# A change to a kernel

A Trainium2 kernel in Tile for eight cores. Each change is traced through the code before it is run; then its result is given, and at the end why.

## The inputs

From the reference program:

~~~python
D_MODEL = 1024
BATCH = 1
SEQ = 512
DEPTH = 2
N_META = 16
CHUNK = 128
PAD = CHUNK - N_META
EPS = 1e-6
SSD_HEADS = 16
SSD_HEAD_DIM = 64
SSD_D_INNER = SSD_HEADS * SSD_HEAD_DIM
SSD_GROUPS = 2
SSD_HEADS_PER_GROUP = SSD_HEADS // SSD_GROUPS
SSD_STATE = 128
SSD_CONV = 4
SSD_CONV_CH = SSD_D_INNER + 2 * SSD_GROUPS * SSD_STATE
MLA_HEADS = 16
MLA_NOPE = 64
MLA_ROPE = 32
MLA_V = 64
MLA_Q_RANK = 384
MLA_KV_RANK = 256
ROPE_BASE = 10000.0
IN_SPLITS = (SSD_D_INNER, SSD_CONV_CH, SSD_HEADS, MLA_Q_RANK, MLA_KV_RANK, MLA_ROPE)
D_IN = sum(IN_SPLITS)
AB_WIDTH = SSD_D_INNER + MLA_HEADS * MLA_V
LRU_WIDTH = 1280
LRU_BLOCKS = 10
LRU_BLOCK = LRU_WIDTH // LRU_BLOCKS
LRU_CONV = 4
LRU_C = 8.0
D_FF = 4 * D_MODEL
N_EVEN = (DEPTH + 1) // 2
N_ODD = DEPTH // 2
kernel_name = 'hybrid_ssd_mla_rglru_sandwich_meta'
~~~

The reference program's inputs, by name, type and shape, before any split over the cores:

~~~text
x: bfloat16 [1, 512, 1024]
meta_tokens: bfloat16 [16, 1024]
mix_pre_g: bfloat16 [2, 1024]
mix_post_g: bfloat16 [2, 1024]
mlp_pre_g: bfloat16 [2, 1024]
mlp_post_g: bfloat16 [2, 1024]
w_up: bfloat16 [2, 1024, 4096]
w_down: bfloat16 [2, 4096, 1024]
w_in: bfloat16 [1, 1024, 3248]
ssd_conv_w: bfloat16 [1, 4, 1536]
ssd_conv_b: bfloat16 [1, 1536]
ssd_dt_bias: bfloat16 [1, 16]
ssd_a_log: bfloat16 [1, 16]
ssd_d: bfloat16 [1, 16]
ssd_norm_g: bfloat16 [1, 1024]
mla_q_norm_g: bfloat16 [1, 384]
mla_w_q_up: bfloat16 [1, 384, 1536]
mla_kv_norm_g: bfloat16 [1, 256]
mla_w_kv_up: bfloat16 [1, 256, 2048]
w_out_ab: bfloat16 [1, 2048, 1024]
rg_w_x: bfloat16 [1, 1024, 1280]
rg_w_y: bfloat16 [1, 1024, 1280]
rg_conv_w: bfloat16 [1, 4, 1280]
rg_conv_b: bfloat16 [1, 1280]
rg_w_a: bfloat16 [1, 10, 128, 128]
rg_b_a: bfloat16 [1, 1280]
rg_w_i: bfloat16 [1, 10, 128, 128]
rg_b_i: bfloat16 [1, 1280]
rg_lambda: bfloat16 [1, 1280]
rg_w_out: bfloat16 [1, 1280, 1024]
~~~

## The kernel

This version passes the check below. Parts that the changes do not touch are left out, as marked.

~~~python
import numpy as np
import ml_dtypes
from concourse import mybir
import concourse.bass as bass
F32 = mybir.dt.float32
BF = mybir.dt.bfloat16
AF = mybir.ActivationFunctionType
ALU = mybir.AluOpType
AX = mybir.AxisListType
G8 = [list(range(8))]
EPS = 1e-6
ALL = ("core_a", "core_b", "hbm")
NEG = -1e30
def input_shard_spec():
    return {
        "w_up": (None, None, ALL),
        "w_down": (None, ALL, None),
        "mla_w_q_up": (None, None, ALL),
        "mla_w_kv_up": (None, None, ALL),
        "ssd_norm_g": (None, ALL),
        "ssd_dt_bias": (None, ALL),
        "ssd_a_log": (None, ALL),
        "ssd_d": (None, ALL),
    }
# ... lines 25 to 36 left out
        sg = -1.0 if j < 16 else 1.0
# ... lines 38 to 81 left out
def kernel(tc, ins, outs):
# ... lines 83 to 92 left out
    TE, V, S, GP, SY = nc.tensor, nc.vector, nc.scalar, nc.gpsimd, nc.sync
    NT = [272, 256]
    NN = [34, 32]
    BASE = [0, 272]
    CH = [[(0, 16), (16, 128), (144, 128)], [(0, 128), (128, 128)]]
    from contextlib import ExitStack
    with ExitStack() as es:
        wp = es.enter_context(tc.sbuf_pool(name="wp", bufs=1))
        xp = es.enter_context(tc.sbuf_pool(name="xp", bufs=1))
        kp = es.enter_context(tc.sbuf_pool(name="kp", bufs=2))
        pp = es.enter_context(tc.psum_pool(name="pp", bufs=1))
        banks = [pp.tile([128, 512], F32, name=f"bk{i}", bufs=1) for i in range(8)]
        slots = {"mm": [banks[i][:, :] for i in range(6)],
                 "ss": [banks[7][:, 128 * i:128 * i + 128] for i in range(4)]}
# ... lines 107 to 109 left out
        def ps(tag, dt=F32):
            fr = slot_free[tag]
            i = min((f, i) for i, f in enumerate(fr) if f is not None)[1]
            fr[i] = None
            t = slots[tag][i]
            t = t.bitcast(BF) if dt == BF else t[:, :]
            owner_of[id(t)] = (tag, i, t)
            return t
        def free(t):
            tag, i, _ = owner_of.pop(id(t))
            slot_free[tag][i] = now[0]
        def slot_time(tag):
            return min((f for f in slot_free[tag] if f is not None), default=None)
        T = {}
        HOP = 0.15
        LAT = {"P": 0.2, "A": 0.17, "V": 0.15, "G": 0.6}
        def rq(eng):
            def f(dur, *deps, ps=None, st=None):
                return (eng, dur, deps, ps, st)
            return f
        rP, rA, rV, rG = rq("P"), rq("A"), rq("V"), rq("G")
        def key(k):
            return ("K", k)
        efree = {"P": 0.0, "A": 0.0, "V": 0.0, "G": 0.0}
        actset = ["natural_log_exp_and_others"]
        LNEXP = "natural_log_exp_and_others"
        GELU = "gelu_apprx_tanh_and_others"
        tasks = []
        def spawn(gen, prio=0.0):
            t = {"g": gen, "prio": prio, "req": None}
            tasks.append(t)
            advance(t, None)
        def advance(t, val):
            try:
                t["req"] = t["g"].send(val)
            except StopIteration:
                t["req"] = None
                tasks.remove(t)
        def warm(gap):
            n = int(WARM * gap / 0.066)
            for _ in range(n // 4):
                TE.matmul(banks[6][:, :], lhsT=junk[:, 0:128], rhs=junk[:], start=True, stop=True)
            for _ in range(n % 4):
                TE.matmul(banks[6][:, 0:128], lhsT=junk[:, 0:128], rhs=junk[:, 0:128], start=True, stop=True)
        WARM = 0.9
# ... lines 155 to 194 left out
        def rcopy(dv, da, *deps):
            return rV(dv, *deps) if max((efree["V"],) + deps) + dv <= max((efree["A"],) + deps) + da else rA(da, *deps)
        def do_copy(rqst, dst, src):
            if rqst[0] == "V":
                return V.tensor_copy(dst, src)
            return act(dst, src, AF.Identity)
        SILU = "silu_and_others"
# ... lines 202 to 204 left out
        xr = xp.tile([82, 1024], BF, name="xr", tag="fo")
        x = ins["x"]
        offA = nc.s_assert_within(SY.snap(34 * pid - 16 * ((pid + 7) // 8)), 0, 222, skip_runtime_bounds_check_because="34*pid-16 for pid>0, 0 for pid 0")
        sel = wp.tile([82, 66], BF, name="sel")
        P0 = wp.tile([16, 128], BF, name="P0")
        P1 = wp.tile([114, 128], BF, name="P1")
        P2 = wp.tile([80, 128], BF, name="P2")
        cb = wp.tile([128, 7 * 128], BF, name="cb")
        psel = wp.tile([128, 88], BF, name="psel")
        sp2 = wp.tile([2, 3], BF, name="sp2")
        sm = wp.tile([2, 388], F32, name="sm")
        cf = wp.tile([128, 384], F32, name="cf")
# ... lines 217 to 235 left out
        ones_t = wp.tile([128, 128], BF, name="ones")
        V.memset(ones_t[:], 1.0)
        ones = ones_t[:]
        junk = wp.tile([128, 512], BF, name="junk")
        V.memset(junk[:], 0.0)
        nones_t = wp.tile([128, 128], BF, name="nones")
# ... lines 242 to 254 left out
        def wload(o, i, depth=2):
# ... lines 256 to 262 left out
            if after is not None:
                tc.add_manual_dep(d.ins, after.ins.name,
# ... lines 265 to 267 left out
        def kload(name, cols, w=128, tag=None):
            t = wp.tile([128, 8, w], BF, name=name, tag=tag or name)
            wload(t[:], win[0, :, cols].rearrange("(k p) f -> p k f", p=128), 6)
            return t
# ... lines 272 to 275 left out
        w_B = wp.tile([128, 8, 128], BF, name="w_B", tag="win1")
        w_C = wp.tile([128, 8, 128], BF, name="w_C", tag="win2")
        w_xs = wp.tile([128, 8, 128], BF, name="w_xs", tag="win0")
        w_z = wp.tile([128, 8, 128], BF, name="w_z", tag="win3")
        qraw = wp.tile([128, 3, 192], BF, name="qraw")
        kvraw = wp.tile([128, 2, 2, 128], BF, name="kvraw")
        tq = wp.tile([128, 528], F32, name="tq")
        kct = wp.tile([128, 2, 528], F32, name="kct")
        V.memset(kct[0:96], 0.0)
        wo = wp.tile([128, 2, 1024], BF, name="wo")
        wm = [wp.tile([128, 8192], BF, name=f"wm{l}", tag=f"wm{l}") for l in range(2)]
        wup = [w[:, 0:4096].rearrange("p (k f) -> p k f", k=8) for w in wm]
        wdn = [w[:, 4096:8192].rearrange("p (k f) -> p k f", k=4) for w in wm]
        rga = wp.tile([128, 2, 128], BF, name="rga")
        rgi = wp.tile([128, 2, 128], BF, name="rgi")
        rgo = wp.tile([128, 2, 1024], BF, name="rgo")
        rgx, rgy = [], []
        coff = {k: SY.snap(v) for k, v in dict(B=2048 + grp, C=2304 + grp, xs=1024 + p128, wo1=1024 + p128, blk=8 + pid % 2).items()}
        def win_load(t, cols):
            wload(t[:], win[0, :, cols].rearrange("(k p) f -> p k f", p=128), 4)
        def load_mlp(l):
            us = ins["w_up"][l].rearrange("(k p) f -> p k f", p=128)
            ds_ = ins["w_down"][l].rearrange("(k p) f -> p k f", p=128)
            for k in range(0, 8, 4):
                wload(wup[l][:, k:k + 4], us[:, k:k + 4])
            for k in range(0, 4, 2):
                wload(wdn[l][:, k:k + 2], ds_[:, k:k + 2])
        def first_loads():
            win_load(w_B, bass.ds(coff["B"], 128))
            win_load(w_C, bass.ds(coff["C"], 128))
        def second_loads():
# ... lines 307 to 316 left out
            SY.dma_start(out=P2[0:40, :], in_=rgp)
            for j, nm in enumerate(("rg_conv_b", "rg_b_a", "rg_b_i", "rg_lambda")):
                SY.dma_start(out=P2[40 + 10 * j:50 + 10 * j, :], in_=ins[nm].rearrange("l (a p) -> (l a) p", p=128))
        def rg_loads():
            blkid = (pid, coff["blk"])
            for b in range(2):
                rgx.append(wp.tile([128, 8, 128], BF, name=f"rgx{b}", tag=f"win{b}"))
                rgy.append(wp.tile([128, 8, 128], BF, name=f"rgy{b}", tag=f"win{2 + b}"))
            for b, off in enumerate((p128, blk2)):
                wload(rgx[b][:], ins["rg_w_x"][0, :, bass.ds(off, 128)].rearrange("(k p) f -> p k f", p=128))
                wload(rgy[b][:], ins["rg_w_y"][0, :, bass.ds(off, 128)].rearrange("(k p) f -> p k f", p=128))
                wload(rga[:, b, :], ins["rg_w_a"][0, bass.ds(blkid[b], 1), :, :].rearrange("o p f -> (o p) f"))
                wload(rgi[:, b, :], ins["rg_w_i"][0, bass.ds(blkid[b], 1), :, :].rearrange("o p f -> (o p) f"))
                wload(rgo[:, b, :], ins["rg_w_out"][0, bass.ds(off, 128), :])
            load_mlp(1)
        def allgather(dst, src, stream, pattern="R p f -> S p R f"):
            with tc.collective(replica_groups=G8, shared_outs=[dst], sems=1, stream=stream) as cc:
                (recv,) = cc.sems
                inc = cc.remote_dma_broadcast_einops(dst, src, remote_sem=recv, repeat=pattern)
                cc.wait_inc(recv, inc, acquire=[dst])
        def reducescatter(dst, src, stream):
            with tc.collective(replica_groups=G8, shared_outs=[dst], shared_ins=[src], sems=1, stream=stream) as cc:
                (recv,) = cc.sems
                inc = cc.remote_dma_broadcast_einops(dst, src, remote_sem=recv, reduce="R p S f -> S p f", op=ALU.add)
                cc.wait_inc(recv, inc, acquire=[dst], acquire_for_writing=[src])
        cst = wp.tile([128, 4], F32, name="cst")
        V.memset(cst[:, 0:1], EPS)
        V.memset(cst[:, 1:2], float(-0.5 * np.log(96.0)))
        V.memset(cst[:, 2:3], float(np.log(0.5)))
        eps_c, lsc_c, lhalf_c = cst[:, 0:1], cst[:, 1:2], cst[:, 2:3]
        one2 = wp.tile([2, 128], F32, name="one2")
        V.memset(one2[:], 1.0)
        ones8 = wp.tile([8, 128], F32, name="ones8")
        V.memset(ones8[:], 1.0)
        hl = wp.tile([128, 2], F32, name="hl")
        V.memset(hl[:], 0.0)
        par0 = wp.tile([128, 16], F32, name="par0")
        par = wp.tile([128, 88], F32, name="par")
        wq = wp.tile([128, 3, 2, 128], BF, name="wq")
        wk = wp.tile([128, 2, 2, 128], BF, name="wk")
        V.memset(wk[:], 0.0)
        wv = wp.tile([128, 2, 2, 64], BF, name="wv")
        dg = wp.tile([128, 3, 4, 128], BF, name="dg")
        rdg = wp.tile([128, 2, 4, 128], BF, name="rdg")
        kT = wp.tile([128, 2, 528], BF, name="kT")
        VB = []
        for c in range(5):
            t = wp.tile([128, 256], BF, name=f"VB{c}")
# ... lines 365 to 367 left out
        for s in range(2):
            for c in range(len(CH[s])):
                t = wp.tile([128, 256], BF, name=f"xdtp{s}{c}")
                V.memset(t[:, 64:128], 0.0)
                xdtp[s].append(t)
        prevp = wp.tile([128, 256], BF, name="prevp")
        V.memset(prevp[:, 64:128], 0.0)
        prevf = wp.tile([128, 2, 64], F32, name="prevf")
        def heads(t, L):
            return t[0:L, :].rearrange("p (h f) -> p h f", h=2)[:, :, 0:64]
        def padded(t, L, h):
            return t[0:L, 64 * h:64 * h + 128]
        halo = [wp.tile([128, 3, 3 + NT[s]], BF, name=f"cv{s}") for s in range(2)]
        V.memset(halo[0][:, :, 0:3], 0.0)
        rhalo = [wp.tile([128, 2, 3 + NT[s]], BF, name=f"rcv{s}") for s in range(2)]
        V.memset(rhalo[0][:, :, 0:3], 0.0)
        s2f = wp.tile([2, 4], F32, name="s2f")
        ea2 = wp.tile([2, 4], F32, name="ea2")
        abc = wp.tile([128, 2], F32, name="abc")
        dcol = wp.tile([128, 1], F32, name="dcol")
        lamc = wp.tile([128, 6, 2], F32, name="lamc")
        cl = wp.tile([128, 2, 2], F32, name="cl")
        hb = wp.tile([128, 2, 2], F32, name="hb")
        hT = [wp.tile([128, 8, NN[s]], F32, name=f"hT{s}") for s in range(2)]
        GAIN = {"mix_pre_g": (par0, 0), "mix_post_g": (par, 0), "mlp_pre_g": (par, 16), "mlp_post_g": (par, 32)}
        def gain(k, layer, n):
            t, c = GAIN[k]
            c += 8 * layer
            return t[:, c:c + 8].unsqueeze(2).to_broadcast([128, 8, n])
        def cwc(i, t):
            c = 48 + 5 * i + t
            return par[:, c:c + 1]
        def cbc(i):
            return cwc(i, 4)
        ng_c = par[:, 63:64]
        qg_c = [par[:, 64 + k:65 + k] for k in range(3)]
        kg_c = [par[:, 67 + k:68 + k] for k in range(2)]
        def rgc(b, j):
            c = 72 + 8 * b + j
            return par[:, c:c + 1]
        ST = [dict(), dict()]
        def prep():
# ... lines 410 to 416 left out
            t = yield rP(0.2, 11.0, ps="mm")
            p = ps("mm")
            TE.matmul(p[:, 0:72], lhsT=P1[:], rhs=psel[0:114, 0:72], start=True, stop=True)
            t = yield rV(0.15, t)
            V.tensor_copy(par[:, 0:72], p[:, 0:72])
            free(p)
            T["par"] = t
            t1 = yield rV(0.1, 11.0)
            V.tensor_copy(s2f[:, 0:3], sp2[:])
            t2 = yield rA(0.2, t1, st=LNEXP)
            act(ea2[:, 0:1], s2f[:, 1:2], AF.Exp)
            t2 = yield rV(0.1, t2)
            V.tensor_scalar(ea2[:, 1:2], ea2[:, 0:1], -1.0, None, ALU.mult)
# ... lines 430 to 464 left out
        def prep_rg():
# ... lines 466 to 473 left out
            t = yield rV(0.1, t)
            V.tensor_copy(par[:, 72:88], p[:, 0:16])
            free(p)
            for b in range(2):
                for t_ in range(4):
                    yield rV(0.1, t)
                    V.tensor_scalar(rdg[:, b, t_], ident, rgc(b, t_), None, ALU.mult)
            for b in range(2):
                t1 = yield rV(0.1, t)
                V.tensor_copy(lamc[:, 0, b:b + 1], rgc(b, 7))
                t1 = yield rV(0.1, t)
                V.tensor_scalar(hb[:, 0, b:b + 1], rgc(b, 5), 0.5, None, ALU.mult)
                t1 = yield rV(0.1, t)
                V.tensor_scalar(hb[:, 1, b:b + 1], rgc(b, 6), 0.5, None, ALU.mult)
            t1 = yield rV(0.1, t1)
            V.tensor_scalar(lamc[:, 1], lamc[:, 0], -1.0, None, ALU.mult)
            t1 = yield rV(0.1, t1)
            V.tensor_tensor(lamc[:, 2], lamc[:, 0], lamc[:, 1], ALU.min)
            t1 = yield rA(0.2, t1, st=LNEXP)
            act(lamc[:, 3], lamc[:, 2], AF.Exp)
            t1 = yield rA(0.2, t1, st=LNEXP)
            act(lamc[:, 3], lamc[:, 3], AF.Ln, bias=1.0)
            t1 = yield rV(0.1, t1)
            V.scalar_tensor_tensor(lamc[:, 4], lamc[:, 1], 0.0, lamc[:, 3], ALU.max, ALU.add)
            t1 = yield rV(0.1, t1)
            V.tensor_scalar(cl[:, 0], lamc[:, 4], -8.0, None, ALU.mult)
            t1 = yield rV(0.1, t1)
            V.tensor_scalar(cl[:, 1], lamc[:, 4], -4.0, None, ALU.mult)
            T["rgp"] = t1
        def rms_g(src, s, t):
            n = NN[s]
            t = yield rA(0.3, t)
            sq = kp.tile([128, 8, 34], BF, name="osq", tag=f"osq{s}", bufs=1)
            act(sq[:, :, 0:n], src, AF.Square)
            t = yield rP(0.5, t, ps="mm")
            sp = ps("mm")
            for d in range(8):
                TE.matmul(sp[:, 0:n], lhsT=ones, rhs=sq[:, d, 0:n], start=(d == 0), stop=(d == 7))
            t = yield rA(0.2, t, st=LNEXP)
            ln = kp.tile([128, 34], F32, name="oln", tag=f"oln{s}", bufs=1)
            act(ln[:, 0:n], sp[:, 0:n], AF.Ln, scale=1.0 / 1024, bias=eps_c)
            free(sp)
            t = yield rA(0.2, t, st=LNEXP)
            r = kp.tile([128, 34], F32, name="or", tag=f"or{s}", bufs=1)
            act(r[:, 0:n], ln[:, 0:n], AF.Exp, scale=-0.5)
            return t, r[:, None, 0:n].to_broadcast([128, 8, n])
        evs = {}
        def send_norm(s, k, layer, t):
            n = NN[s]
            t1 = yield rV(0.35, t)
            hg = kp.tile([128, 8, 34], F32, name="ohg", tag=f"og{s}", bufs=1)
            V.tensor_tensor(hg[:, :, 0:n], hT[s][:], gain(k, layer, n), ALU.mult)
            t2, r = yield from rms_g(hT[s][:], s, t)
            t = yield rV(0.35, t1, t2)
            hn = xp.tile([128, 8, n], BF, name=f"hn{s}", tag=f"hn{s}", bufs=2)
# ... lines 529 to 532 left out
            if s == 1 and not T.get("started1"):
                T["started1"] = 0.0
                t1 = yield key("lat0s")
                t = max(t, t1)
            t = yield rG(2.0, t)
            ev = xp.tile([128, 8, 8, n], BF, name=f"ev{s}", tag=f"ev{s}", bufs=1)
            allgather(ev[:].rearrange("p r a b -> p r (a b)"), hn[:].rearrange("p a b -> p (a b)"), f"m{s}")
            evs[s] = ev
            return t
        def owner(s, msend, post, layer, t):
            n = NN[s]
            t = yield rG(3.3, t)
            mr = xp.tile([128, 8, n], BF, name=f"mr{s}", tag=f"mr{s}", bufs=2)
            reducescatter(mr[:].rearrange("p a b -> p (a b)"), msend[:].rearrange("p r a b -> p r (a b)"), f"m{s}")
            t1 = yield rV(0.3, t)
            mg = kp.tile([128, 8, 34], F32, name="omg", tag=f"og{s}", bufs=1)
            V.tensor_tensor(mg[:, :, 0:n], mr[:], gain(post, layer, n), ALU.mult)
            t2, r = yield from rms_g(mr[:], s, t)
            t = yield rV(0.35, t1, t2)
            V.tensor_tensor(mg[:, :, 0:n], mg[:, :, 0:n], r, ALU.mult)
            t = yield rV(0.35, t)
            V.tensor_tensor(hT[s][:], hT[s][:], mg[:, :, 0:n], ALU.add)
            return t
        def init(s):
            n = NN[s]
# ... lines 558 to 568 left out
        def proj(s, w, ev, p):
            for k in range(8):
                TE.matmul(p[:, 0:NT[s]], lhsT=w[:, k, :], rhs=ev[:, :, k, :], start=(k == 0), stop=(k == 7))
        PJ = 1.2
        def lat_task(s, t_ev):
# ... lines 574 to 579 left out
            lsend = xp.tile([128, N], BF, name=f"ls{s}")
# ... lines 581 to 585 left out
            lat = xp.tile([128, 8, N], BF, name=f"lat{s}", tag=f"lat{s}")
# ... lines 587 to 592 left out
        def dt_task(s, t_ev):
# ... lines 594 to 600 left out
            rw = xp.tile([2, N], F32, name=f"rw{s}")
# ... lines 602 to 605 left out
            xp_ = ps("ss")
            for ci, (o, L) in enumerate(CH[s]):
                TE.matmul(xp_[:, 2 * ci:2 * ci + 2], lhsT=rw[:, o:o + 128], rhs=I2, start=True, stop=True)
            w = 2 * nch
            d = wp.tile([128, 6, 6], F32, name=f"dts{s}")
# ... lines 611 to 613 left out
            t = yield rV(0.08, t)
            V.scalar_tensor_tensor(d[:, 1, 0:w], d[:, 0, 0:w], -1.0, d[:, 0, 0:w], ALU.mult, ALU.min)
            t = yield rA(0.2, t, st=LNEXP)
            act(d[:, 1, 0:w], d[:, 1, 0:w], AF.Exp)
            t = yield rA(0.2, t, st=LNEXP)
            act(d[:, 1, 0:w], d[:, 1, 0:w], AF.Ln, bias=1.0)
            t = yield rV(0.08, t)
            V.scalar_tensor_tensor(d[:, 0, 0:w], d[:, 0, 0:w], 0.0, d[:, 1, 0:w], ALU.max, ALU.add)
            t1 = yield rV(0.08, t)
            V.tensor_tensor(d[:, 2, 0:w].rearrange("p (c h) -> p c h", h=2), d[:, 0, 0:w].rearrange("p (c h) -> p c h", h=2),
                            abc[:, None, :].to_broadcast([128, nch, 2]), ALU.mult)
            t2 = yield rV(0.08, t)
            V.tensor_scalar(d[:, 1, 0:w], d[:, 0, 0:w], 1e-30, None, ALU.max)
            t2 = yield rA(0.2, t2, st=LNEXP)
            act(d[:, 1, 0:w], d[:, 1, 0:w], AF.Ln)
            t3 = yield rP(0.25 * nch, t1, ps="ss")
            cs = ps("ss")
            for ci, (o, L) in enumerate(CH[s]):
                r_ = d[0:L, 2, 2 * ci:2 * ci + 2]
                for j, m in enumerate((triF, triS, onesF)):
                    TE.matmul(cs[:, 6 * j + 2 * ci:6 * j + 2 * ci + 2], lhsT=m[0:L, :], rhs=r_, start=True, stop=True)
            t4 = yield rV(0.08, t3, t2)
            V.tensor_tensor(d[:, 3, 0:w], d[:, 1, 0:w], cs[:, 0:w], ALU.subtract)
            t5 = yield rA(0.2, t3, st=LNEXP)
            act(d[:, 4:6, 0:w], cs[:, 6:18].rearrange("p (a b) -> p a b", a=2)[:, :, 0:w], AF.Exp)
            free(cs)
            t5 = yield rV(0.08, t5)
# ... lines 641 to 645 left out
            for ci, (o, L) in enumerate(CH[s]):
# ... lines 647 to 649 left out
                for h in range(2):
                    l_ = d[0:L, 2, 2 * ci + h:2 * ci + h + 1].to_broadcast([L, 128])
                    TE.matmul(pv[:, h, 0:L], lhsT=l_, rhs=triF[0:L, 0:L], start=(h == 0), stop=True, skip_group_check=True)
                te = yield rA(0.3, t, st=LNEXP)
                ea = kp.tile([128, 2, 128], BF, name="ea", tag=f"ea{s}{ci}", bufs=1)
                act(ea[:, :, 0:L], pv[:, :, 0:L], AF.Exp)
                t = yield rP(0.2, te)
                for h in range(2):
                    TE.matmul(pv[0:L, h, 0:L], lhsT=ident[0:L, 0:L], rhs=mask_kq[0:L, 0:L], start=False, stop=True, skip_group_check=True)
                dec = kp.tile([128, 2, 128], BF, name="dec", tag=f"dec{s}{ci}", bufs=1)
                for h in range(2):
                    td_ = yield rA(0.22, t, t4, st=LNEXP)
                    act(dec[0:L, h, 0:L], pv[0:L, h, 0:L], AF.Exp, bias=d[0:L, 3, 2 * ci + h:2 * ci + h + 1])
                free(p)
                decs.append((ea, dec, te, td_))
                T[f"dec{s}{ci}"] = max(te, td_)
        def z_task(s, t_ev):
            st, ev, N = ST[s], evs[s], NT[s]
            t = yield rP(PJ, t_ev, ps="mm")
            p = ps("mm")
            proj(s, w_z, ev, p)
            st["silu_in"][3] = p
            T[f"si{s}3"] = t
        def conv_task(s, t_ev, i, j, w):
            st, ev, N = ST[s], evs[s], NT[s]
            t = yield rP(PJ, t_ev, ps="mm")
            p = ps("mm")
            proj(s, w, ev, p)
            if s == 1:
                yield key(f"halo{i}")
            q = rcopy(0.38, 0.3, t)
            t = yield q
            do_copy(q, halo[s][:, i, 3:3 + N], p[:, 0:N])
            free(p)
            if s == 0:
                T[f"halo{i}"] = t
            else:
                t = yield rV(0.1, t)
                V.tensor_copy(halo[1][:, i, 0:3], halo[0][:, i, NT[0]:NT[0] + 3])
            tdg = yield key("dg")
            t = yield rP(0.55, t, tdg, ps="mm")
            p = ps("mm")
            for k in range(4):
                TE.matmul(p[:, 0:N], lhsT=dg[:, i, k], rhs=halo[s][:, i, k:k + N], start=(k == 0), stop=(k == 3))
            st["silu_in"][i] = p
            T[f"si{s}{i}"] = t
        def silu_task(s):
            st, N = ST[s], NT[s]
            t = 0.0
            for i in range(4):
                t1 = yield key(f"si{s}{i}")
                t = max(t, t1)
            zs = xp.tile([128, N], BF, name=f"zs{s}")
            st["zs"] = zs
            for i in (1, 2, 0, 3):
                t1 = yield rA(0.3, t, st=SILU)
                p = st["silu_in"][i]
                if i == 3:
                    act(zs[:], p[:, 0:N], AF.Silu)
                    T[f"zs{s}"] = t1
                else:
                    act(st["xbc"][:, i], p[:, 0:N], AF.Silu, bias=cbc(i))
                    T[f"xbc{s}{i}"] = t1
                free(p)
        def mix0(s, t_ev):
            st, N = ST[s], NT[s]
            st["xbc"] = xp.tile([128, 3, N], BF, name=f"xbc{s}")
            pr = 0.3 * s
            spawn(lat_task(s, t_ev), pr)
            spawn(dt_task(s, t_ev), pr + 0.02)
            spawn(conv_task(s, t_ev, 1, 0, w_B), pr + 0.04)
            spawn(conv_task(s, t_ev, 2, 1, w_C), pr + 0.05)
            spawn(conv_task(s, t_ev, 0, 2, w_xs), pr + 0.06)
            spawn(z_task(s, t_ev), pr + 0.08)
            st["silu_in"] = {}
            spawn(silu_task(s), pr)
            spawn(ssd(s), pr)
            t1 = yield key(f"ssd{s}")
            t3 = yield key(f"wry{s}")
            t = yield rV(0.3, t1, t3)
            gT = xp.tile([128, N], BF, name=f"gT{s}")
            V.scalar_tensor_tensor(gT[:], st["y2"][:], ng_c, st["wry"][:, 0:N], ALU.mult, ALU.mult)
            t2 = yield key(f"mla{s}0")
            t4 = yield key(f"mla{s}1")
            ms, t = yield from out_proj(s, [wo[:, 0, :], wo[:, 1, :]], [gT[:], st["oT"][:]], t, max(t2, t4))
            return ms, t
        def ssd(s):
            st, N = ST[s], NT[s]
            tB = yield key(f"xbc{s}1")
            tC = yield key(f"xbc{s}2")
            tX = yield key(f"xbc{s}0")
            td = yield key(f"dts{s}")
            tB = max(tB, tC)
            xbc, d = st["xbc"], st["d"]
            xs, Bm, Cm = xbc[:, 0], xbc[:, 1], xbc[:, 2]
            y1 = xp.tile([128, N], BF, name=f"y1{s}")
            for ci, (o, L) in enumerate(CH[s]):
# ... lines 747 to 763 left out
                if not last:
                    xw = kp.tile([128, 2, 64], BF, name="xw", tag=f"xw{s}", bufs=2)
# ... lines 766 to 768 left out
                if not last:
                    bt = kp.tile([128, 128], BF, name="bt", tag=f"bt{s}", bufs=2)
# ... lines 771 to 779 left out
                M = kp.tile([128, 2, 128], BF, name="M", tag=f"M{s}", bufs=2)
# ... lines 781 to 784 left out
                if not first:
                    C2 = kp.tile([128, 2, 128], BF, name="C2", tag=f"C2{s}", bufs=2)
# ... lines 787 to 819 left out
            y2 = xp.tile([128, N], BF, name=f"y2{s}")
            V.tensor_tensor(y2[:], y1[:], st["zs"][:], ALU.mult)
            t = yield rA(0.3, t)
            sq = kp.tile([128, 272], BF, name="ysq", tag=f"ysq{s}", bufs=1)
# ... lines 824 to 829 left out
            srow = xp.tile([1, N], F32, name=f"srow{s}")
# ... lines 831 to 833 left out
            s8 = xp.tile([8, N], F32, name=f"s8{s}")
# ... lines 835 to 844 left out
        def rstd_wide(s, src_ps, N, scale, bias, tag, t):
            t = yield rA(0.3, t, st=LNEXP)
            ln = kp.tile([128, 272], F32, name="wln", tag=f"wln{s}{tag}", bufs=1)
            act(ln[:, 0:N], src_ps, AF.Ln, scale=scale, bias=eps_c)
            t = yield rA(0.3, t, st=LNEXP)
            r = ln
            if bias is None:
                act(r[:, 0:N], ln[:, 0:N], AF.Exp, scale=-0.5)
            else:
                act(r[:, 0:N], ln[:, 0:N], AF.Exp, scale=-0.5, bias=bias)
            return t, r
        def mla_k(s, t0, t, sq):
# ... lines 857 to 864 left out
            kvn = kp.tile([128, 2, 272], BF, name="kvn", tag=f"kvn{s}", bufs=1)
            V.tensor_tensor(kvn[:, :, 0:N], lat[:, 3:5, :], rk[:, None, 0:N].to_broadcast([128, 2, N]), ALU.mult)
            tkr = yield rV(0.6, t0)
            krc = kp.tile([128, 2, 272], BF, name="krc", tag=f"krc{s}", bufs=1)
# ... lines 869 to 896 left out
        def mla_q(s, t0, t, sq):
# ... lines 898 to 905 left out
            T2 = kp.tile([128, 272], F32, name="T2", tag=f"T2{s}", bufs=1)
            V.tensor_tensor(T2[:, 0:N], rq_[:, 0:N], tq[:, g0:g0 + N], ALU.mult)
            tw = yield key("wqk")
            qT = xp.tile([128, 2, N], BF, name=f"qT{s}", tag=f"qT{s}")
# ... lines 910 to 919 left out
        def mla(s, t0):
            st, N, g0 = ST[s], NT[s], BASE[s]
            lat = st["lat"]
            sq = kp.tile([128, 5, 272], BF, name="lsq", tag=f"lsq{s}", bufs=1)
# ... lines 924 to 927 left out
            st["oT"] = xp.tile([128, N], BF, name=f"oT{s}")
            st["ld"] = kp.tile([128, 272], F32, name="ld", tag=f"ld{s}", bufs=1)
# ... lines 930 to 934 left out
        def mla_max(s, h, tqk, Ds):
            N, g0, qT = NT[s], BASE[s], ST[s]["qT"]
            for ci, (o, L) in enumerate(CH[s]):
# ... lines 938 to 948 left out
                mx = kp.tile([128, 2], F32, name="mx", tag=f"mx{s}{h}", bufs=2)
# ... lines 950 to 956 left out
                D = kp.tile([128, 128], BF, name="D", tag=f"D{s}{h}", bufs=3 - s)
# ... lines 958 to 971 left out
        def mla_head(s, h):
# ... lines 973 to 978 left out
            KB = [(0, 16), (16, 128), (144, 128)] + ([(272, 128), (400, 128)] if s else [])
# ... lines 980 to 989 left out
            for kb in range(len(KB) + 1):
                if kb < len(KB):
                    ko, KL = KB[kb]
                    lo = max(0, ko - g0)
                    cs = [(ci, o, L) for ci, (o, L) in enumerate(CH[s]) if o >= lo]
                    t = yield rP(0.15 + 0.1 + 0.1 * len(cs), tqk, tD, ps="mm")
                    p = ps("mm")
                    TE.matmul(p[0:KL, lo:N], lhsT=kT[:, h, ko:ko + KL], rhs=qT[:, h, lo:N], start=True, stop=False)
                    if ko >= g0:
                        TE.matmul(p[0:KL, lo:lo + KL], lhsT=ident[0:KL, 0:KL], rhs=mask_kq[0:KL, 0:KL], start=False, stop=False)
                    for j, (ci, o, L) in enumerate(cs):
                        TE.matmul(p[0:KL, o:o + L], lhsT=nones[0:L, 0:KL], rhs=Ds[ci][0:L, 0:L], start=False, stop=(j == len(cs) - 1))
                    t = yield rA(0.3, t, st=LNEXP)
                    pT = kp.tile([128, 272], BF, name="pT", tag=f"pT{s}{h}", bufs=2)
                    act(pT[0:KL, lo:N], p[0:KL, lo:N], AF.Exp)
                    free(p)
                if pend is not None:
                    pkb, ppT, pt = pend
                    ko, KL = KB[pkb]
                    lo = max(0, ko - g0)
                    tl = yield rP(0.15, pt, tv, ps="mm" if po is None else None)
                    if po is None:
                        po = ps("mm")
                    TE.matmul(po[:, lo:N], lhsT=padded(VB[pkb], KL, h), rhs=ppT[0:KL, lo:N], start=(pkb == 0), stop=(pkb == len(KB) - 1))
                if kb < len(KB):
                    pend = (kb, pT, t)
            a, b = (0, 64) if h == 0 else (64, 0)
            ld = st["ld"]
            t = yield rA(0.3, tl, st=LNEXP)
            act(ld[a:a + 64, 0:N], po[b:b + 64, 0:N], AF.Ln)
            t = yield rA(0.3, t, st=LNEXP)
            act(ld[a:a + 64, 0:N], ld[a:a + 64, 0:N], AF.Exp, scale=-1.0)
            t = yield rV(0.4, t)
            V.tensor_tensor(oT[a:a + 64, :], po[a:a + 64, 0:N], ld[a:a + 64, 0:N], ALU.mult)
# ... lines 1024 to 1026 left out
        def out_proj(s, lhs_list, rhs_list, t, t2=0.0):
            N, n = NT[s], NN[s]
            ms = xp.tile([128, 8, 8, n], BF, name=f"ms{s}", tag=f"ms{s}", bufs=1)
            K = len(lhs_list)
            te = 0.0
            for d in range(8):
                tp = yield rP(0.137 * K, t, t2, ps="mm")
                p = ps("mm")
                for k in range(K):
                    TE.matmul(p[:, 0:N], lhsT=lhs_list[k][:, d * 128:(d + 1) * 128], rhs=rhs_list[k], start=(k == 0), stop=(k == K - 1))
                src = p[:, 0:N].rearrange("p (r j) -> p r j", r=8)
                q = rcopy(0.38, 0.3, tp)
                te = max(te, (yield q))
                do_copy(q, ms[:, :, d, :], src)
                free(p)
            return ms, te
        def mlp(s, l, t_ev):
            N, ev = NT[s], evs[s]
            u = xp.tile([128, 4, N], BF, name=f"u{s}", tag=f"u{s}")
            tu = 0.0
            for f in range(4):
                t = yield rP(PJ, t_ev, ps="mm")
                p = ps("mm")
                for k in range(8):
                    TE.matmul(p[:, 0:N], lhsT=wup[l][:, k, f * 128:(f + 1) * 128], rhs=ev[:, :, k, :], start=(k == 0), stop=(k == 7))
                t = yield rA(0.32, t)
                rl = kp.tile([128, 272], F32, name="rl", tag=f"rl{s}", bufs=2)
                act(rl[:, 0:N], p[:, 0:N], AF.Relu)
                free(p)
                tu = yield rV(0.35, t)
                V.tensor_tensor(u[:, f], rl[:, 0:N], rl[:, 0:N], ALU.mult)
            return (yield from out_proj(s, [wdn[l][:, k, :] for k in range(4)], [u[:, k] for k in range(4)], tu))
        def rgx_task(s, t_ev, b):
            st, N, ev = ST[s], NT[s], evs[s]
            xrt, tr, ti = st["xrt"], st["tr"], st["ti"]
            t = yield rP(PJ, t_ev, ps="mm")
            p = ps("mm")
            proj(s, rgx[b], ev, p)
            if s == 1:
                yield key(f"rh{b}")
            t = yield rV(0.4, t)
            V.tensor_copy(rhalo[s][:, b, 3:3 + N], p[:, 0:N])
            free(p)
            if s == 1:
                t = yield rV(0.1, t)
                V.tensor_copy(rhalo[1][:, b, 0:3], rhalo[0][:, b, NT[0]:NT[0] + 3])
            else:
                T[f"rh{b}"] = t
            trg = yield key("rgp")
            t = yield rP(0.55, t, trg, ps="mm")
            p = ps("mm")
            for k in range(4):
                TE.matmul(p[:, 0:N], lhsT=rdg[:, b, k], rhs=rhalo[s][:, b, k:k + N], start=(k == 0), stop=(k == 3))
            tx = yield rV(0.4, t)
            V.tensor_scalar(xrt[:, b], p[:, 0:N], rgc(b, 4), None, ALU.add)
            free(p)
            for k, (w, dst) in enumerate(((rga, tr), (rgi, ti))):
                t = yield rP(0.15, tx, ps="mm")
                p = ps("mm")
                TE.matmul(p[:, 0:N], lhsT=w[:, b, :], rhs=xrt[:, b], start=True, stop=True)
                t = yield rA(0.37, t, st=GELU)
                act(dst[:, b], p[:, 0:N], AF.Tanh, scale=0.5, bias=hb[:, k, b:b + 1])
                free(p)
            T[f"gx{s}{b}"] = t
        def rgy_task(s, t_ev, b):
            st, N, ev = ST[s], NT[s], evs[s]
            t = yield rP(PJ, t_ev, ps="mm")
            p = ps("mm")
            proj(s, rgy[b], ev, p)
            t = yield rA(0.3, t, st=GELU)
            act(st["gy"][:, b], p[:, 0:N], AF.Gelu_apprx_tanh)
            free(p)
            T[f"gyp{s}{b}"] = t
        def mix1(s, t_ev):
            st, N, ev = ST[s], NT[s], evs[s]
            st["xrt"] = xrt = xp.tile([128, 2, N], BF, name=f"xrt{s}", tag=f"y1{s}x")
            st["gy"] = gy = xp.tile([128, 2, N], BF, name=f"gy{s}", tag=f"gy{s}")
            st["tr"] = tr = xp.tile([128, 2, N], F32, name=f"tr{s}", tag=f"bcs{s}")
            st["ti"] = ti = xp.tile([128, 2, N], F32, name=f"ti{s}", tag=f"lat{s}")
            pr = 0.1 * s
            for b in range(2):
                spawn(rgx_task(s, t_ev, b), pr)
            for b in range(2):
                spawn(rgy_task(s, t_ev, b), pr + 0.3)
            tg = max((yield key(f"gx{s}0")), (yield key(f"gx{s}1")))
            ty = max((yield key(f"gyp{s}0")), (yield key(f"gyp{s}1")))
            tu = yield rV(0.65, tg)
            uu = xp.tile([128, 2, 272], F32, name="uu", tag=f"u{s}")
            V.scalar_tensor_tensor(uu[:, :, 0:N], ti[:], 1.0, xrt[:], ALU.add, ALU.mult)
            aa = xp.tile([128, 2, 272], F32, name="aa", tag=f"sg{s}2")
            e2 = (kp if s == 0 else wp).tile([128, 2, 272], F32, name="e2", tag="lsq0" if s == 0 else "kct", bufs=1)
            for b in range(2):
                t = yield rA(0.3, tg, st=LNEXP)
                act(e2[:, b, 0:N], tr[:, b], AF.Exp, scale=cl[:, 0, b:b + 1], bias=cl[:, 0, b:b + 1])
            t = yield rV(0.5, t)
            V.tensor_scalar(e2[:, :, 0:N], e2[:, :, 0:N], float(np.float32(1.0 - 2.0 ** -24)), None, ALU.min)
            for b in range(2):
                ta = yield rA(0.3, tg, st=LNEXP)
                act(aa[:, b, 0:N], tr[:, b], AF.Exp, scale=cl[:, 1, b:b + 1], bias=cl[:, 1, b:b + 1])
            t = yield rA(0.5, t, st=LNEXP)
            act(e2[:, :, 0:N], e2[:, :, 0:N], AF.Ln, scale=-1.0, bias=1.0)
            t = yield rA(0.5, t, st=LNEXP)
            act(e2[:, :, 0:N], e2[:, :, 0:N], AF.Exp, scale=0.5, bias=lhalf_c)
            t = yield rV(0.65, t, tu)
            V.tensor_tensor(uu[:, :, 0:N], uu[:, :, 0:N], e2[:, :, 0:N], ALU.mult)
            go = xp.tile([128, 2, N], BF, name=f"go{s}", tag=f"qT{s}")
            if s == 1:
                tA = yield key("hl0")
                t = max(t, tA)
            tgo = 0.0
            for b in range(2):
                t1 = yield rV(0.6, t, ta)
                hs = e2
                V.tensor_tensor_scan(hs[:, b, 0:N], aa[:, b, 0:N], uu[:, b, 0:N], hl[:, b:b + 1], ALU.mult, ALU.add)
                if s == 0:
                    t2 = yield rV(0.1, t1)
                    V.tensor_copy(hl[:, b:b + 1], hs[:, b, N - 1:N])
                    T["hl0b"] = t2
                tgo = yield rV(0.35, t1, ty)
                V.scalar_tensor_tensor(go[:, b], hs[:, b, 0:N], 1.0 if b == 0 else 0.25, gy[:, b], ALU.mult, ALU.mult)
            if s == 0:
                T["hl0"] = t2
            return (yield from out_proj(s, [rgo[:, 0, :], rgo[:, 1, :]], [go[:, 0], go[:, 1]], tgo))
        def final(s, t):
            n = NN[s]
            t = yield rV(0.35, t)
            hb16 = xp.tile([128, 8, n], BF, name=f"fh{s}", tag=f"hn{s}", bufs=2)
# ... lines 1154 to 1159 left out
            fo = xp.tile([n, 1024], BF, name=f"fo{s}", tag=f"u{s}")
# ... lines 1161 to 1163 left out
            fa = wp.tile([n, 8, 1024], BF, name=f"fa{s}", tag="wm0")
            allgather(fa[:], fo[:], f"m{s}")
            if s == 0:
                SY.dma_start(out=out[0, 0:18, :], in_=fa[16:34, 0, :])
                SY.dma_start(out=out[0, 18:256, :].rearrange("(r p) f -> p r f", p=34), in_=fa[:, 1:8, :])
            else:
                SY.dma_start(out=out[0, 256:512, :].rearrange("(r p) f -> p r f", p=32), in_=fa[:])
        def main(s):
            t = yield from init(s)
            if s == 1:
                T["rgprep"] = 0.0
            ms, t = yield from mix0(s, t)
            t = yield from owner(s, ms, "mix_post_g", 0, t)
            t = yield from send_norm(s, "mlp_pre_g", 0, t)
            ms, t = yield from mlp(s, 0, t)
            t = yield from owner(s, ms, "mlp_post_g", 0, t)
            t = yield from send_norm(s, "mix_pre_g", 1, t)
            ms, t = yield from mix1(s, t)
            t = yield from owner(s, ms, "mix_post_g", 1, t)
            t = yield from send_norm(s, "mlp_pre_g", 1, t)
            ms, t = yield from mlp(s, 1, t)
            t = yield from owner(s, ms, "mlp_post_g", 1, t)
            yield from final(s, t)
        ET = mybir.EngineType
        with tc.manual_schedule(engines={ET.PE, ET.Activation, ET.DVE}):
# ... lines 1189 to 1194 left out
~~~

## The check

Each version is built for the chip and then run in the instruction-level simulator with its race detector on. The run must end, and the outputs must be finite and agree with the reference within bounds. A version can fail by a data race, a semaphore race, a deadlock, NaN or inf, wrong values, a read of memory that it has not written, or a refusal by the build. The simulator fills memory that was never written with NaN and refuses most reads of bytes that still belong to an earlier tile. Tile gives a tile its slot at its first write; tiles of one tag take their slots in the order in which the code first writes them, while other ready work may be reordered; a deadlock over slots is found when the kernel is built. The race detector takes semaphore waits and drains, with what follows from them, as order. Queue order serves between TensorE's matmuls and transposes, except in the row-tile case below; on another engine it does not order a compute instruction's write after an earlier compute instruction's read, whatever the distance. It also counts as data races, when nothing orders them, two engines on one PSUM bank and 32-partition quadrant, reads included; two matmuls from different row tiles of one tiling mode into one bank and quadrant; and two Pool instructions in which different Q7 cores both read or both write the same 16 partitions, the cores being counted from each operand's start partition. A wait on an engine's compute instruction covers its earlier compute instructions. Most reads of SBUF or PSUM bytes last written under another tensor's name are refused, padding included.

## Change 1, to the kernel above

~~~diff
--- before.py
+++ after.py
@@ -342,8 +342,7 @@
         cst = wp.tile([128, 4], F32, name="cst")
         V.memset(cst[:, 0:1], EPS)
         V.memset(cst[:, 1:2], float(-0.5 * np.log(96.0)))
-        V.memset(cst[:, 2:3], float(np.log(0.5)))
-        eps_c, lsc_c, lhalf_c = cst[:, 0:1], cst[:, 1:2], cst[:, 2:3]
+        eps_c, lsc_c = cst[:, 0:1], cst[:, 1:2]
         one2 = wp.tile([2, 128], F32, name="one2")
         V.memset(one2[:], 1.0)
         ones8 = wp.tile([8, 128], F32, name="ones8")
@@ -352,6 +351,7 @@
         V.memset(hl[:], 0.0)
         par0 = wp.tile([128, 16], F32, name="par0")
         par = wp.tile([128, 88], F32, name="par")
+        ncb = wp.tile([128, 3], F32, name="ncb")
         wq = wp.tile([128, 3, 2, 128], BF, name="wq")
         wk = wp.tile([128, 2, 2, 128], BF, name="wk")
         V.memset(wk[:], 0.0)
@@ -420,6 +420,8 @@
             t = yield rV(0.15, t)
             V.tensor_copy(par[:, 0:72], p[:, 0:72])
             free(p)
+            t = yield rV(0.1, t)
+            V.tensor_scalar(ncb[:], par[:, 52:67].rearrange("p (a b) -> p a b", b=5)[:, :, 0], -1.0, None, ALU.mult)
             T["par"] = t
             t1 = yield rV(0.1, 11.0)
             V.tensor_copy(s2f[:, 0:3], sp2[:])
@@ -482,9 +484,9 @@
                 t1 = yield rV(0.1, t)
                 V.tensor_copy(lamc[:, 0, b:b + 1], rgc(b, 7))
                 t1 = yield rV(0.1, t)
-                V.tensor_scalar(hb[:, 0, b:b + 1], rgc(b, 5), 0.5, None, ALU.mult)
+                V.tensor_scalar(hb[:, 0, b:b + 1], rgc(b, 5), -1.0, None, ALU.mult)
                 t1 = yield rV(0.1, t)
-                V.tensor_scalar(hb[:, 1, b:b + 1], rgc(b, 6), 0.5, None, ALU.mult)
+                V.tensor_scalar(hb[:, 1, b:b + 1], rgc(b, 6), -1.0, None, ALU.mult)
             t1 = yield rV(0.1, t1)
             V.tensor_scalar(lamc[:, 1], lamc[:, 0], -1.0, None, ALU.mult)
             t1 = yield rV(0.1, t1)
@@ -496,9 +498,9 @@
             t1 = yield rV(0.1, t1)
             V.scalar_tensor_tensor(lamc[:, 4], lamc[:, 1], 0.0, lamc[:, 3], ALU.max, ALU.add)
             t1 = yield rV(0.1, t1)
-            V.tensor_scalar(cl[:, 0], lamc[:, 4], -8.0, None, ALU.mult)
+            V.tensor_scalar(cl[:, 0], lamc[:, 4], -16.0, None, ALU.mult)
             t1 = yield rV(0.1, t1)
-            V.tensor_scalar(cl[:, 1], lamc[:, 4], -4.0, None, ALU.mult)
+            V.tensor_scalar(cl[:, 1], lamc[:, 4], -8.0, None, ALU.mult)
             T["rgp"] = t1
         def rms_g(src, s, t):
             n = NN[s]
@@ -663,13 +665,32 @@
                 free(p)
                 decs.append((ea, dec, te, td_))
                 T[f"dec{s}{ci}"] = max(te, td_)
+        def sig_tail(e, n, t):
+            t = yield rV(0.06 + n / 1900.0, t)
+            V.tensor_scalar(e, e, 1e18, None, ALU.min)
+            t = yield rA(0.2 + n / 1400.0, t)
+            act(e, e, AF.Ln, bias=1.0)
+            t = yield rA(0.2 + n / 1400.0, t)
+            act(e, e, AF.Exp, scale=-1.0)
+            return t
+        def sigmoid(s, src, n, t, nbias, scale=-1.0):
+            t = yield rA(0.37, t)
+            e = kp.tile([128, 272], F32, name="rl", tag=f"rl{s}", bufs=2)
+            act(e[:, 0:n], src, AF.Exp, scale=scale, bias=nbias)
+            t = yield from sig_tail(e[:, 0:n], n, t)
+            return t, e[:, 0:n]
         def z_task(s, t_ev):
             st, ev, N = ST[s], evs[s], NT[s]
             t = yield rP(PJ, t_ev, ps="mm")
             p = ps("mm")
             proj(s, w_z, ev, p)
-            st["silu_in"][3] = p
-            T[f"si{s}3"] = t
+            zs = xp.tile([128, N], BF, name=f"zs{s}")
+            st["zs"] = zs
+            t, sg = yield from sigmoid(s, p[:, 0:N], N, t, 0.0)
+            t = yield rV(0.38, t)
+            V.tensor_tensor(zs[:], p[:, 0:N], sg, ALU.mult)
+            free(p)
+            T[f"zs{s}"] = t
         def conv_task(s, t_ev, i, j, w):
             st, ev, N = ST[s], evs[s], NT[s]
             t = yield rP(PJ, t_ev, ps="mm")
@@ -691,26 +712,11 @@
             p = ps("mm")
             for k in range(4):
                 TE.matmul(p[:, 0:N], lhsT=dg[:, i, k], rhs=halo[s][:, i, k:k + N], start=(k == 0), stop=(k == 3))
-            st["silu_in"][i] = p
-            T[f"si{s}{i}"] = t
-        def silu_task(s):
-            st, N = ST[s], NT[s]
-            t = 0.0
-            for i in range(4):
-                t1 = yield key(f"si{s}{i}")
-                t = max(t, t1)
-            zs = xp.tile([128, N], BF, name=f"zs{s}")
-            st["zs"] = zs
-            for i in (1, 2, 0, 3):
-                t1 = yield rA(0.3, t, st=SILU)
-                p = st["silu_in"][i]
-                if i == 3:
-                    act(zs[:], p[:, 0:N], AF.Silu)
-                    T[f"zs{s}"] = t1
-                else:
-                    act(st["xbc"][:, i], p[:, 0:N], AF.Silu, bias=cbc(i))
-                    T[f"xbc{s}{i}"] = t1
-                free(p)
+            t, sg = yield from sigmoid(s, p[:, 0:N], N, t, ncb[:, i:i + 1])
+            t = yield rV(0.38, t)
+            V.scalar_tensor_tensor(st["xbc"][:, i], p[:, 0:N], cbc(i), sg, ALU.add, ALU.mult)
+            free(p)
+            T[f"xbc{s}{i}"] = t
         def mix0(s, t_ev):
             st, N = ST[s], NT[s]
             st["xbc"] = xp.tile([128, 3, N], BF, name=f"xbc{s}")
@@ -721,8 +727,6 @@
             spawn(conv_task(s, t_ev, 2, 1, w_C), pr + 0.05)
             spawn(conv_task(s, t_ev, 0, 2, w_xs), pr + 0.06)
             spawn(z_task(s, t_ev), pr + 0.08)
-            st["silu_in"] = {}
-            spawn(silu_task(s), pr)
             spawn(ssd(s), pr)
             t1 = yield key(f"ssd{s}")
             t3 = yield key(f"wry{s}")
@@ -1058,7 +1062,7 @@
             return (yield from out_proj(s, [wdn[l][:, k, :] for k in range(4)], [u[:, k] for k in range(4)], tu))
         def rgx_task(s, t_ev, b):
             st, N, ev = ST[s], NT[s], evs[s]
-            xrt, tr, ti = st["xrt"], st["tr"], st["ti"]
+            xrt, gt = st["xrt"], st["gt"]
             t = yield rP(PJ, t_ev, ps="mm")
             p = ps("mm")
             proj(s, rgx[b], ev, p)
@@ -1080,29 +1084,35 @@
             tx = yield rV(0.4, t)
             V.tensor_scalar(xrt[:, b], p[:, 0:N], rgc(b, 4), None, ALU.add)
             free(p)
-            for k, (w, dst) in enumerate(((rga, tr), (rgi, ti))):
+            for k, w in enumerate((rga, rgi)):
                 t = yield rP(0.15, tx, ps="mm")
                 p = ps("mm")
                 TE.matmul(p[:, 0:N], lhsT=w[:, b, :], rhs=xrt[:, b], start=True, stop=True)
-                t = yield rA(0.37, t, st=GELU)
-                act(dst[:, b], p[:, 0:N], AF.Tanh, scale=0.5, bias=hb[:, k, b:b + 1])
+                t = yield rA(0.37, t)
+                act(gt[:, b, k], p[:, 0:N], AF.Exp, scale=-1.0, bias=hb[:, k, b:b + 1])
                 free(p)
+            t = yield from sig_tail(gt[:, b], 2 * N, t)
             T[f"gx{s}{b}"] = t
         def rgy_task(s, t_ev, b):
             st, N, ev = ST[s], NT[s], evs[s]
             t = yield rP(PJ, t_ev, ps="mm")
             p = ps("mm")
             proj(s, rgy[b], ev, p)
-            t = yield rA(0.3, t, st=GELU)
-            act(st["gy"][:, b], p[:, 0:N], AF.Gelu_apprx_tanh)
+            t1 = yield rA(0.37, t)
+            e = kp.tile([128, 272], F32, name="gw", tag=f"gw{s}", bufs=1)
+            act(e[:, 0:N], p[:, 0:N], AF.Square)
+            t1 = yield rV(0.38, t1)
+            V.scalar_tensor_tensor(e[:, 0:N], e[:, 0:N], float(1.0 / 0.044715), p[:, 0:N], ALU.add, ALU.mult)
+            t1, sg = yield from sigmoid(s, e[:, 0:N], N, t1, 0.0, float(-2.0 * np.sqrt(2.0 / np.pi) * 0.044715))
+            t = yield rV(0.38, t1)
+            V.tensor_tensor(st["gy"][:, b], p[:, 0:N], sg, ALU.mult)
             free(p)
             T[f"gyp{s}{b}"] = t
         def mix1(s, t_ev):
             st, N, ev = ST[s], NT[s], evs[s]
             st["xrt"] = xrt = xp.tile([128, 2, N], BF, name=f"xrt{s}", tag=f"y1{s}x")
             st["gy"] = gy = xp.tile([128, 2, N], BF, name=f"gy{s}", tag=f"gy{s}")
-            st["tr"] = tr = xp.tile([128, 2, N], F32, name=f"tr{s}", tag=f"bcs{s}")
-            st["ti"] = ti = xp.tile([128, 2, N], F32, name=f"ti{s}", tag=f"lat{s}")
+            st["gt"] = gt = xp.tile([128, 2, 2, N], F32, name=f"gt{s}", tag=f"lat{s}")
             pr = 0.1 * s
             for b in range(2):
                 spawn(rgx_task(s, t_ev, b), pr)
@@ -1112,21 +1122,21 @@
             ty = max((yield key(f"gyp{s}0")), (yield key(f"gyp{s}1")))
             tu = yield rV(0.65, tg)
             uu = xp.tile([128, 2, 272], F32, name="uu", tag=f"u{s}")
-            V.scalar_tensor_tensor(uu[:, :, 0:N], ti[:], 1.0, xrt[:], ALU.add, ALU.mult)
+            V.tensor_tensor(uu[:, :, 0:N], gt[:, :, 1], xrt[:], ALU.mult)
             aa = xp.tile([128, 2, 272], F32, name="aa", tag=f"sg{s}2")
             e2 = (kp if s == 0 else wp).tile([128, 2, 272], F32, name="e2", tag="lsq0" if s == 0 else "kct", bufs=1)
             for b in range(2):
                 t = yield rA(0.3, tg, st=LNEXP)
-                act(e2[:, b, 0:N], tr[:, b], AF.Exp, scale=cl[:, 0, b:b + 1], bias=cl[:, 0, b:b + 1])
+                act(e2[:, b, 0:N], gt[:, b, 0], AF.Exp, scale=cl[:, 0, b:b + 1])
             t = yield rV(0.5, t)
             V.tensor_scalar(e2[:, :, 0:N], e2[:, :, 0:N], float(np.float32(1.0 - 2.0 ** -24)), None, ALU.min)
             for b in range(2):
                 ta = yield rA(0.3, tg, st=LNEXP)
-                act(aa[:, b, 0:N], tr[:, b], AF.Exp, scale=cl[:, 1, b:b + 1], bias=cl[:, 1, b:b + 1])
+                act(aa[:, b, 0:N], gt[:, b, 0], AF.Exp, scale=cl[:, 1, b:b + 1])
             t = yield rA(0.5, t, st=LNEXP)
             act(e2[:, :, 0:N], e2[:, :, 0:N], AF.Ln, scale=-1.0, bias=1.0)
             t = yield rA(0.5, t, st=LNEXP)
-            act(e2[:, :, 0:N], e2[:, :, 0:N], AF.Exp, scale=0.5, bias=lhalf_c)
+            act(e2[:, :, 0:N], e2[:, :, 0:N], AF.Exp, scale=0.5)
             t = yield rV(0.65, t, tu)
             V.tensor_tensor(uu[:, :, 0:N], uu[:, :, 0:N], e2[:, :, 0:N], ALU.mult)
             go = xp.tile([128, 2, N], BF, name=f"go{s}", tag=f"qT{s}")
~~~

### Trace

1. Hunks in diff order.
- `cst`: the memset of column 2 and `lhalf_c` go.
- New `ncb` [128,3] F32 in `wp`; in `prep` it is written from `par[:, 52:67]` by VectorE.
- `prep_rg`: `hb` becomes -bias, and `cl` becomes -16 and -8 times `lamc[:, 4]`.
- New `sig_tail` (V min, A Ln, A Exp, in place) and `sigmoid` (A Exp into a tile of tag `rl{s}`, bufs=2).
- `z_task` and `conv_task` use `sigmoid` directly; `silu_task`, `silu_in` and the keys `si…` go.
- `rgx_task`: `gt[:, b, k]` replaces `tr` and `ti`; `rgy_task`: new tile of tag `gw{s}`, bufs=1, plus `sigmoid`.
- `mix1`: `gt` [128,2,2,N] F32 under tag `lat{s}`, with the formulas for `uu`, `e2` and `aa` changed.

2. Does `ncb` select the biases? `cbc(i)` is column 48+5i+4, so 52, 57, 62. The slice 52:67 has 15 columns, split a=3, b=5, and index 0 gives 52, 57, 62. It is written after `V.tensor_copy(par[:, 0:72], …)` and before `T["par"] = t`. A conv task reads it after `yield key("dg")`. The line that sets that key is left out; `dg` is made from `par`, so the ordering in the code is consistent with the write coming first.

3. Is the gate arithmetic the same? Before: exp(-4L(1+tanh(v/2))) is exp(-8L·sigmoid(v)). Now `cl[:, 1]` is -8L and its scale multiplies the sigmoid: equal. `cl[:, 0]` at -16L gives its square. `uu` was (1+tanh)·x times 0.5·sqrt(1-a²); now it is sigmoid·x times sqrt(1-a²), so dropping `lhalf_c` balances. No printed line still reads `lhalf_c`.

4. Gelu: `e` is (p²+1/0.044715)·p, scaled by -2·sqrt(2/π)·0.044715, which is -2·sqrt(2/π)·(p+0.044715p³). p·sigmoid of the positive form is the tanh gelu. Silu with bias: Exp of -(p)-cb, then (p+cb)·sg. Both agree. Overflow of Exp is clamped by `ALU.min` at 1e18, and Ln(1+1e18) is finite; an inf before the clamp needs an argument above 88, which the printed lines do not suggest.

5. Operands: each VectorE instruction has one PSUM input (`p`) and one SBUF input, all starting at partition 0. The Trainium skill's PSUM page allows at most one PSUM tensor input, so these hold. A bank is read by ACT and then by VectorE; the final multiply depends on `sg`, which depends on the ACT Exp that read the bank. In `rgy_task` the Square precedes the first VectorE read of `p` through `e`. No conflict there.

6. Does `gt` fit `lat{s}`? `lat` is 8·N·2 = 16N bytes, `gt` is 4·N·4 = 16N bytes. `lat` is last read in `mla` of layer 0, and `gt` is first written in `mix1`, after `owner` and `mlp` of that stream. Closed. Columns: `gt[:, b, 0]` is the a gate and `gt[:, b, 1]` the i gate, both written by Exp before `sig_tail(gt[:, b], 2 * N, t)` reads them. New space is about 1088 bytes per stream for `gw` plus `ncb`; the full total cannot be formed.

7. Do the slots of `rl{s}` suffice? In `mix0` four tasks of one stream (conv 1, 2, 0 and z) run concurrently, and each takes one tile from two slots. Life of a tile: Exp on ACT (first write), V min, Ln on ACT, Exp on ACT, V multiply (last read). The body is under `tc.manual_schedule(engines={PE, Activation, DVE})`, so ACT runs in the order the modelled scheduler emits, and the skill states ACT is strict FIFO. Only `ps=` slots enter that model: no yield mentions `rl`.

8. Consequence: the third tile's first Exp waits for the release of one of the first two tiles, which needs that task's Ln and second Exp, both on ACT. If the third Exp is emitted before either of those in both tasks, ACT waits on an instruction behind it. Is such an order reachable? First Exp at 0 ends at 0.37; V min costs 0.06+272/1900 = 0.20; Ln and Exp cost 0.39 each. With `LAT` on each crossing (0.17 and 0.15), Ln starts near 0.9 and the second Exp near 1.5. The conv matmuls cost 0.55 each and projections 1.2.

9. Arrivals: if the three conv matmuls wait together, on `dg` or on copies, they finish 0.55 apart, so Exps become ready at 0, 0.55 and 1.1: the third precedes the second Exp near 1.5. If projections interleave (conv 0.55, proj 1.2), a task's second successor arrives near 1.75, against about 1.5 for its second Exp. ACT also carries the dt, latent and attention work; when several Exps are queued behind it, each V trip leaves a gap into which the next first Exp goes. The fourth tile repeats the same condition. The scheduler `run` is left out, so the exact order is not printed, but nothing printed forbids the bad one.

10. The removed `silu_task` waited for all four keys and used no such tile; each `AF.Silu` freed its bank without returning to ACT. That protection is gone. `mlp` shares the tag, but its Relu tile needs only a VectorE multiply afterwards, so no ACT cycle arises there.

11. `gw{s}` has one slot for two `rgy_task`s. b=0: Square on ACT, V multiply 0.38, then the sigmoid Exp on ACT is the last read, starting about 1.1 to 1.4 after Square. b=1's projection can finish 1.2 after b=0's, making its Square ready about then. Square b=1 emitted before Exp b=0 waits for a release that stands behind it. A rgx matmul in between can widen the gap, and VectorE contention delays Exp b=0. This is a second place of the same cycle, in two streams.

12. Weighing: values, shapes, legality and PSUM order hold. The one serious exposure is slots: four concurrent ACT–V–ACT tiles on two `rl{s}` slots, and two on one `gw{s}` slot, in an ACT order fixed without regard to them. The margins are small and there are several chances, in both streams. The forecast is a slot deadlock found when the kernel is built, with a pass left possible because `run` decides the order.

Verdict before the run: it deadlocks (chance of passing: 35 in 100).

### Result

The version deadlocked.

~~~text
concourse.bass_interp.DeadlockException: Deadlock detected!
Tile gw_1490 (needed by I-1491, InstActivation from kernel.py::1103) is waiting for a slot of tag 'gw0' of pool 'kp' (bufs=1); all of that tag's slots are held by gw_1485.
If the tiles on a line above must be live at the same time, raise bufs= for their tag or give some of them another tag.
Core 0, ins I-1493, InstActivation from kernel.py::516 deadlocked waiting for instruction I-1491, InstActivation from kernel.py::1103 to start in instruction I-1493
Core 0, ins I-1494, InstTensorScalarPtr from kernel.py::1105 deadlocked waiting for instruction I-1491, InstActivation from kernel.py::1103 to complete in instruction I-1494
Core 0, ins I-1496, InstActivation from kernel.py::679 deadlocked waiting for instruction I-1493, InstActivation from kernel.py::516 to start in instruction I-1496
Core 0, ins I-1498, InstActivation from kernel.py::520 deadlocked waiting for instruction I-1493, InstActivation from kernel.py::516 to complete in instruction I-1498
Core 0, ins I-1498, InstActivation from kernel.py::520 deadlocked waiting for instruction I-1496, InstActivation from kernel.py::679 to start in instruction I-1498
Core 0, ins I-1499, InstTensorScalarPtr from kernel.py::670 deadlocked waiting for instruction I-1496, InstActivation from kernel.py::679 to complete in instruction I-1499
Core 0, ins I-1499, InstTensorScalarPtr from kernel.py::670 deadlocked waiting for instruction I-1494, InstTensorScalarPtr from kernel.py::1105 to start in instruction I-1499
Core 0, ins I-1501, InstActivation from kernel.py::679 deadlocked waiting for instruction I-1494, InstTensorScalarPtr from kernel.py::1105 to complete in instruction I-1501
Core 0, ins I-1501, InstActivation from kernel.py::679 deadlocked waiting for instruction I-1496, InstActivation from kernel.py::679 to start in instruction I-1501
Core 0, ins I-1501, InstActivation from kernels/tile_ow
~~~

## Trying a fix

Step 11 found this: `gw_1485` is the first `rgy_task`'s tile, I-1491 (line 1103) the second's Square, and I-1496 (line 679) the first's sigmoid Exp behind it. Steps 7 to 10 name the same slip on `rl{s}`, mended too. The message is cut at its end.

~~~diff
--- before.py
+++ after.py
@@ -674,10 +674,11 @@
             act(e, e, AF.Exp, scale=-1.0)
             return t
-        def sigmoid(s, src, n, t, nbias, scale=-1.0):
+        def sigmoid(s, src, n, t, nbias, scale=-1.0, e=None):
             t = yield rA(0.37, t)
-            e = kp.tile([128, 272], F32, name="rl", tag=f"rl{s}", bufs=2)
-            act(e[:, 0:n], src, AF.Exp, scale=scale, bias=nbias)
-            t = yield from sig_tail(e[:, 0:n], n, t)
-            return t, e[:, 0:n]
+            if e is None:
+                e = kp.tile([128, 272], F32, name="rl", tag=f"rl{s}", bufs=2)[:, 0:n]
+            act(e, src, AF.Exp, scale=scale, bias=nbias)
+            t = yield from sig_tail(e, n, t)
+            return t, e
         def z_task(s, t_ev):
             st, ev, N = ST[s], evs[s], NT[s]
@@ -687,5 +688,5 @@
             zs = xp.tile([128, N], BF, name=f"zs{s}")
             st["zs"] = zs
-            t, sg = yield from sigmoid(s, p[:, 0:N], N, t, 0.0)
+            t, sg = yield from sigmoid(s, p[:, 0:N], N, t, 0.0, e=st["sw"][:, 1])
             t = yield rV(0.38, t)
             V.tensor_tensor(zs[:], p[:, 0:N], sg, ALU.mult)
@@ -713,5 +714,5 @@
             for k in range(4):
                 TE.matmul(p[:, 0:N], lhsT=dg[:, i, k], rhs=halo[s][:, i, k:k + N], start=(k == 0), stop=(k == 3))
-            t, sg = yield from sigmoid(s, p[:, 0:N], N, t, ncb[:, i:i + 1])
+            t, sg = yield from sigmoid(s, p[:, 0:N], N, t, ncb[:, i:i + 1], e=st["sw"][:, 0] if i == 0 else None)
             t = yield rV(0.38, t)
             V.scalar_tensor_tensor(st["xbc"][:, i], p[:, 0:N], cbc(i), sg, ALU.add, ALU.mult)
@@ -721,4 +722,5 @@
             st, N = ST[s], NT[s]
             st["xbc"] = xp.tile([128, 3, N], BF, name=f"xbc{s}")
+            st["sw"] = xp.tile([128, 2, N], F32, name=f"sw{s}")
             pr = 0.3 * s
             spawn(lat_task(s, t_ev), pr)
@@ -1100,9 +1102,9 @@
             proj(s, rgy[b], ev, p)
             t1 = yield rA(0.37, t)
-            e = kp.tile([128, 272], F32, name="gw", tag=f"gw{s}", bufs=1)
+            e = kp.tile([128, 272], F32, name="rl", tag=f"rl{s}", bufs=2)
             act(e[:, 0:N], p[:, 0:N], AF.Square)
             t1 = yield rV(0.38, t1)
             V.scalar_tensor_tensor(e[:, 0:N], e[:, 0:N], float(1.0 / 0.044715), p[:, 0:N], ALU.add, ALU.mult)
-            t1, sg = yield from sigmoid(s, e[:, 0:N], N, t1, 0.0, float(-2.0 * np.sqrt(2.0 / np.pi) * 0.044715))
+            t1, sg = yield from sigmoid(s, e[:, 0:N], N, t1, 0.0, float(-2.0 * np.sqrt(2.0 / np.pi) * 0.044715), e=e[:, 0:N])
             t = yield rV(0.38, t1)
             V.tensor_tensor(st["gy"][:, b], p[:, 0:N], sg, ALU.mult)
~~~

Each `rgy_task` now works in place in one `rl{s}` tile, two tiles on two slots. In `mix0` convs 1 and 2 take the `rl{s}` slots; conv 0 and z take halves of `sw{s}`. Space: `sw` adds 2176 and 2048 bytes, dropping `gw` returns 2176; the change likely also freed 4224 with `tr`. The remaining risks are a left-out user of these tags and wrong values hidden by the deadlock. A pass is likely. Chance of passing: 82 in 100.

The patched version passed the check.

The pass confirms that the `gw{s}` cycle is gone and the values stay within bounds, on the simulator and not on a chip. The patch cures the fault: each `rgy_task` works in place in one tile, and the two fit two slots. It costs space for `sw{s}`. That I-1496 is the first task's Exp is likely; the message does not name the task. The `mix0` hunks were not tested alone, so their need is unproven, and the 4224 bytes freed are a guess at left-out lines.

## Why change 1 failed

The deciding rule, in the message, is that a tile waits at its first write for a free slot of its tag; ACT's order is fixed under `tc.manual_schedule`, and the modelled scheduler's requests count only `ps=` slots. Before the change `rgy_task` took no scratch tile: one `AF.Gelu_apprx_tanh` wrote `gy`.

On a chip. The build stops while the instructions are being ordered, so no program exists and nothing reaches a chip.

The trace in hindsight. Step 11 decided it. Step 12 put the `rl{s}` slots beside it with equal weight. The result does not show a deadlock there: `gw0` is the tag reported short of a slot, and stream 0 reaches its `rgy_task`s only through its layer-0 sigmoids, so those had not locked. The patched version also takes two of the four layer-0 sigmoids off those slots, so its pass does not tell whether they would have locked. Step 5's "each VectorE instruction has one PSUM input" is too wide, since the min in `sig_tail` and the new `uu` multiply read no PSUM, but its conclusion holds. Steps 8, 9 and 11 rested their timings on the left-out `run`, and step 2 on the unseen line that sets `dg`. The first result settles that a bad order on `gw0` was reached; the pass supports the arithmetic of steps 3 and 4 within the check's bounds.

To carry over. When one ACT instruction becomes an ACT–VectorE–ACT chain through a scratch tile under a manual schedule, count the tasks that can be inside the chain at once against the tag's `bufs`, and check whether the next task's first write can be placed on ACT ahead of an ACT instruction that must run before a slot is released.
